# A change to a kernel

A Trainium2 kernel in raw Bass. Each change is traced through the code before it is run; then its result is given, and at the end why.

## The inputs

From the reference program:

~~~python
D_MODEL = 1024
BATCH = 1
SEQ = 256
DEPTH = 1
HGRN_EXPAND = 128
HGRN_WIDTH = D_MODEL
HGRN_HEADS = HGRN_WIDTH // HGRN_EXPAND
HGRN_HEAD_V = HGRN_WIDTH // HGRN_HEADS
HGRN_CHUNK = 16
POOL_WINDOWS = (2, 4, 8, 16)
POOL_GROUPS = len(POOL_WINDOWS)
POOL_WIDTH = D_MODEL
POOL_GROUP_DIM = POOL_WIDTH // POOL_GROUPS
D_FF = 4 * D_MODEL
IN_COLS = 4 * HGRN_WIDTH + POOL_WIDTH + 2 * D_MODEL
DEEPNORM_ALPHA = (2.0 * DEPTH) ** 0.25
DEEPNORM_BETA = (8.0 * DEPTH) ** -0.25
LN_EPS = 1e-5
RMS_EPS = 1e-6
N_MEM = 256
EPS = 1e-6
NEG = -1e30
ROPE_THETA = 10000.0
MOBA_HEADS = 8
MOBA_HD = 64
MOBA_WIDTH = MOBA_HEADS * MOBA_HD
MOBA_BLOCK = 256
MOBA_TOPK = 3
Q_CHUNK = 128
GMLP_GROUPS = 8
GMLP_GD = 64
GMLP_WIDTH = GMLP_GROUPS * GMLP_GD
GMLP_CHUNK = 128
N_BRANCH = 2
IN_COLS_2 = 3 * MOBA_WIDTH + 2 * GMLP_WIDTH + N_BRANCH * D_MODEL
XA_HEADS = 4
XA_HD = 128
XA_WIDTH = XA_HEADS * XA_HD
PEER_HEADS = 8
PEER_NKEYS = 128
PEER_N = PEER_NKEYS * PEER_NKEYS
PEER_DQ = 256
def setup_inputs(seed=0):
    out = dict(first_inputs(seed))
    for name, value in second_inputs(seed + 1).items():
        if name != "x":
            out[name + "_2"] = value
    return out
def setup_inputs(seed=0):
    import zlib
    import numpy as np
    out = dict(_drawn_inputs(seed))
    spreads = {}
    factors = {'lb_logits': 3.216,
     'hgrn_norm_g': 3.805,
     'norm_mix_g_2': 4.353,
     'gmlp_norm_g_2': 6.915,
     'norm_xa_g_2': 8.0,
     'norm_mem_g_2': 8.0,
     'norm_ffn_g_2': 27.84,
     'final_g_2': 31.91}
    for name, (base, spread) in spreads.items():
        noise = np.random.default_rng([zlib.crc32(name.encode()), seed]).standard_normal(out[name].shape)
        drawn = base * np.exp(spread * noise) if base else spread * noise
        out[name] = __import__('jax').numpy.asarray(drawn.astype(out[name].dtype))
    for name, factor in factors.items():
        out[name] = (out[name] * factor).astype(out[name].dtype)
    return out
~~~

## The kernel

This version passes the check below. Parts that the changes do not touch are left out, as marked.

~~~python
from contextlib import ExitStack
import numpy as np
import concourse.bass as bass
import concourse.mybir as mybir
P = 128
T = 256
MT = T // P
D = 1024
DC = D // P
HEADS = 8
CH = 16
NCH = T // CH
# ... lines 13 to 17 left out
PH, NK, TOPK = 8, 128, 16
# ... lines 19 to 35 left out
BLOCK, RING, GROUPS = {}, {}, {}
# ... lines 37 to 41 left out
WIDE, WBLOCKS = {}, {}
_w = 0
for _n, _k in [("i", 2), ("wo", 2), ("down", 8), ("wo2", 2), ("xo", 1)]:
    WIDE[_n], WBLOCKS[_n] = _w, _k
# ... lines 46 to 82 left out
        self.eng, self.sem, self.n, self.dyn = eng, sem, 0, 0
        self.met = None
    def do(self, ins):
        ins.then_inc(self.sem, 1)
        self.n += 1
    def sync(self):
        self.wait(self.sem, self.dyn + self.n)
# ... lines 90 to 113 left out
def build(nc, weights, vecs, consts, xT, x, mem, rows, gws, gbs, subkeys, experts, out):
    ctx = ExitStack()
    with ctx:
# ... lines 117 to 131 left out
        def sem(name):
            return ctx.enter_context(nc.semaphore(name))
# ... lines 134 to 138 left out
        ident, ones = C("ident"), C("ones")
        raw = [unit(f"raw{s}", s, [P, DC, 256]) for s in range(4)]
        w_lo = [unit(f"w_lo{s}", s, [P, DC, 256], F32R) for s in range(4)]
        w_hi = [unit(f"w_hi{s}", 4 + s, [P, DC, 256], F32R) for s in range(4)]
# ... lines 143 to 145 left out
        opA, opB = pair("opA", 8, DC), pair("opB", 10, DC)
        both_C = unit("both_C", 12, [P, 2, DC, T], F32R)
        opC = both_C[:, 0, :, :], both_C[:, 1, :, :]
        XF = unit("XF", 14, [P, DC, T])
# ... lines 150 to 172 left out
        XR = unit("XR", 23, [P, MT, D])
# ... lines 174 to 199 left out
        MA = unit("MA", 9, [P, DC, T])
# ... lines 201 to 205 left out
        H4 = unit("H4", 10, [P, DC, T])
        PQW = {j: unit(f"PQW{j}", u, [P, DC, 256])
# ... lines 208 to 215 left out
        for n, u in enumerate((1, 2, 5, 6, 12)):
# ... lines 217 to 230 left out
        R = {u: unit(f"R{u}", u, [P, 2 * D]) for u in sorted(_uses)}
# ... lines 232 to 234 left out
        YO = unit("YO", 17, [P, MT, D])
# ... lines 236 to 252 left out
        coef = small("coef", [P, 2, TOPK])
# ... lines 254 to 265 left out
        psum = ctx.enter_context(nc.psum_tensor("ps", [P, 8, 512], F32))
        def bank(r):
            return psum[:, r % 2, :]
        def aux(a):
            return psum[:, 2 + a % 2, :]
# ... lines 271 to 277 left out
        def aux_bank(name, j):
            if name == "h4Ta":
                return psum[:, 4 + j, :]
            if name == "ln1T" and j >= 2:
                return psum[:, 4 + j, :]
            return psum[:, 2 + j, :] if name in TURNED and j >= 2 else aux(AUX[name] + j)
        def up_banks(s):
            return psum[:, 4 + 2 * (s % 2):6 + 2 * (s % 2), :]
# ... lines 286 to 288 left out
        def wait_query(eng, j, m):
            if m:
                eng.wait_ge(gemm_done, half_end(PQ0 + j))
            else:
                eng.wait_ge(half_done, 5 + j)
            return bank(RING["pq"] + QUERIES.index((j, m)))[:, 0:T]
        raw_ready = [sem(f"raw_ready{s}") for s in range(4)]
# ... lines 296 to 301 stand in the diff
        wide_drained = sem("wide_drained")
        aux_drained = [sem(f"aux_drained{s}") for s in range(2)]
        small_in, vec_in, x_in, xr_in, mem_in = sem("small_in"), sem("vec_in"), [sem("x_in0"), sem("x_in1")], sem("xr_in"), sem("mem_in")
        rows_in, gml_in, sk_in, rows2_in = (
            sem("rows_in"), sem("gml_in"), sem("sk_in"), sem("rows2_in"))
        dve_step, act_step, pool_step = sem("dve_step"), sem("act_step"), sem("pool_step")
        lb_diff, lb_exp = sem("lb_diff"), sem("lb_exp")
# ... lines 309 to 335 left out
        fin_x, fin_sq, fin_ms, fin_sd, fin_r, fin_y, fin_z, stored = (
            sem("fin_x"), sem("fin_sq"), sem("fin_ms"), sem("fin_sd"), sem("fin_r"), sem("fin_y"),
            sem("fin_z"), sem("stored"))
        def group(eng, stage, j):
            eng.wait_ge(gemm_done, group_end(stage, j))
            return bank(RING[stage] + j)
        def drain(ins, stage, j):
            ins.then_inc(drained[(RING[stage] + j) % 2], 1)
        def wait_drained(eng, stage, j):
            r = RING[stage] + j
            eng.wait_ge(drained[r % 2], r // 2 + 2)
        def wide(eng, stage, n):
            eng.wait_ge(gemm_done, half_end(BLOCK[stage] + WBLOCKS[stage] * (n // 2 + 1) - 1))
            return psum[:, 4 + n, :]
        def wait_wide(eng, stage, n):
            eng.wait_ge(wide_drained, WIDE[stage] + n)
# ... lines 352 to 354 left out
        def has_hi(eng, name, j):
            eng.wait_ge(split_hi, SPLIT[name] + j + 1)
        def has_lo(eng, name, j):
            eng.wait_ge(split_lo, SPLIT[name] + j + 1)
# ... lines 359 to 382 left out
        def wait_row(eng, it, k):
            if not isinstance(it, int):
                n = LOOPED[0] * TOPK + k
                eng.wait_ge(row_in[UNIT_OF[n]], (it - LOOPED[0]) * 16 + 16 * NTH[n])
                return R[UNIT_OF[n]]
            n = it * TOPK + k
            eng.wait_ge(row_in[UNIT_OF[n]], 16 * NTH[n])
            return R[UNIT_OF[n]]
# ... lines 391 to 394 left out
        def _(sp):
            def load_x(h):
                sp.dma_start(XF[:, 4 * h:4 * h + 4, :], xT[:, 4 * h:4 * h + 4, :]).then_inc(x_in[h], 16)
            def load(b, s, after=None):
                if after is not None:
                    sp.wait_ge(gemm_done, after)
                sp.dma_start(raw[s][:, :, :].rearrange("p a b -> p (a b)"),
# ... lines 402 to 418 stand in the diff
                    load(i * 4 + (4 + s), s, i * 8 + half_end(s))
            def load_query(j):
                sp.dma_start(PQW[j][:, :, :].rearrange("p a b -> p (a b)"), weights[PQ0 + j]
                             ).then_inc(pq_in[j], 16)
            load(BLOCK["xq"] + 1, (BLOCK["xq"] + 1) % 4, half_end(BLOCK["wo2"] + 1))
            sp.wait_ge(m2_ready, 4)
            load_query(2)
            load_query(3)
            for j in range(2):
                load(BLOCK["xo"] + j, (BLOCK["xo"] + j) % 4, half_end(BLOCK["wo2"] + 2 + j))
            load_query(6)
            load_query(7)
            for j in range(2):
# ... lines 432 to 442 stand in the diff
            def take(s, ready):
                pe.wait_ge(lo_ready, ready)
                return w_hi[s], w_lo[s]
            def free_bank(r):
                pe.wait_ge(drained[r % 2], r // 2 + 1)
            def parts(w, op):
                return ((w[0], op[1]), (w[1], op[0]), (w[0], op[0]))
            def across(dst, w, op, ks, first=True, last=True, k0=0):
                for c in range(2):
                    for i in ks:
                        for n, (a, b) in enumerate(parts(w, op)):
                            mm = pe.matmul(dst[:, c * T:(c + 1) * T], a[:, i, c * P:(c + 1) * P],
                                           b[:, k0 + i, :],
                                           start=(first and c == 0 and i == ks[0] and n == 0),
                                           stop=(last and i == ks[-1] and n == 2),
                                           skip_group_check=True)
                return mm
            def down(dst, w, op, ks, first=True, last=True, k0=0):
                for m in range(MT):
                    for i in ks:
                        for n, (a, b) in enumerate(parts(w, op)):
                            mm = pe.matmul(dst[:, m * 256:(m + 1) * 256],
                                           b[:, k0 + i, m * P:(m + 1) * P], a[:, i, :],
                                           start=(first and m == 0 and i == ks[0] and n == 0),
                                           stop=(last and i == ks[-1] and n == 2),
                                           skip_group_check=True)
                return mm
            def halves_of(kind, dst, s, op, ready, need=None, first=True, last=True, k0=0, mid=None):
                for h in range(2):
# ... lines 472 to 474 left out
                    if need:
                        has_lo(pe, *need[h])
                    kind(dst, w, op, range(4 * h, 4 * h + 4), first and h == 0, last and h == 1, k0
                         ).then_inc(gemm_done, 1)
            def one(stage, j, op, kind, need=None, mid=None):
                r, b = RING[stage] + j, BLOCK[stage] + j
                free_bank(r)
                halves_of(kind, bank(r), b % 4, op, half_end(b, 0), need, mid=mid)
            def query(j, m, hs=(0, 1)):
                i, b = QUERIES.index((j, m)), PQ0 + j
                r = RING["pq"] + i
                w = raw[b % 4] if j < 2 else PQW[j]
                for h in hs:
                    if h == 0:
                        free_bank(r)
                        pe.wait_ge(*((raw_ready[b % 4], 16 * (b // 4 + 1)) if j < 2 else (pq_in[j], 16)))
                    if j == 0:
                        wait_aux(pe, ("h4Ta", "h4Tb")[m], h)
                    for c in range(2):
                        for k in range(4 * h, 4 * h + 4):
                            mm = pe.matmul(bank(r)[:, c * P:(c + 1) * P], w[:, k, c * P:(c + 1) * P],
                                           H4[:, k, m * P:(m + 1) * P], start=(c == 0 and k == 0),
                                           stop=(k == 7), skip_group_check=True)
                    if m:
                        mm.then_inc(gemm_done, 1)
# ... lines 500 to 511 left out
            def wide_groups(stage, op, name=None, mid=None):
                for g in range(2):
                    if mid and g == 1:
                        mid()
                    for k in range(WBLOCKS[stage]):
                        b = BLOCK[stage] + WBLOCKS[stage] * g + k
                        for h in range(2):
                            w = take(b % 4, half_end(b, h))
                            if name and g == 0:
                                has_lo(pe, name, 2 * k + h)
                            for m in range(MT):
                                for i in (2 * h, 2 * h + 1):
                                    for n, (a, o) in enumerate(parts(w, op)):
                                        mm = pe.matmul(
                                            psum[:, 4 + 2 * g + m, :], o[:, 4 * k + i, m * P:(m + 1) * P],
# ... lines 527 to 529 left out
                                            skip_group_check=True)
# ... lines 531 to 533 left out
                            mm.then_inc(gemm_done, 1)
            def first_of(name):
                return ((name, 1), (name, 3))
            def halves(stage, j, op, kind, need=None):
                b = BLOCK[stage] + j
                for h in range(2):
                    r = RING[stage] + 2 * j + h
                    w = take(b % 4, half_end(b, h))
                    if need and h == 0:
                        has_lo(pe, need, 1)
                    free_bank(r)
                    kind(bank(r), w, op, range(4 * h, 4 * h + 4), k0=-4 * h).then_inc(gemm_done, 1)
            def free_aux(name, j=0):
                a = AUX[name] + j
                if name == "h4Ta":
                    wait_wide(pe, "xo", 1 + j)
# ... lines 550 to 552 left out
            def transposes(name, j, pieces):
                dst = free_aux(name, j)
                for n, src in enumerate(pieces):
                    mm = pe.transpose(dst[:, n * P:(n + 1) * P], src, ident)
                mm.then_inc(aux_done, 1)
            def to_across(name, src, j):
                transposes(name, j, [src[:, m, c * P:(c + 1) * P] for c in (2 * j, 2 * j + 1)
                                     for m in range(MT)])
            pe.wait_ge(zeros_in, 1)
# ... lines 562 to 568 stand in the diff
                one("q", j, opA, across)
            wide_groups("i", opA)
            def ke_turn(n):
                m, q = n // 2, n % 2
                if n == 0:
                    pe.wait_ge(small_in, 16)
                    pe.wait_ge(ke2_ready, 1)
                transposes("kT", n, [KE2[:, 4 * q + h, m * P:(m + 1) * P] for h in range(4)])
            def scores(n):
                m, q = n // 2, n % 2
                dst = free_aux("sc", n)
                for h in range(4):
                    t = slice(m * P, (m + 1) * P)
# ... lines 582 to 584 left out
            def cross(n):
                m, q = n // 2, n % 2
                dst = free_aux("sx", n)
                for h in range(4):
                    t = slice(m * P, (m + 1) * P)
# ... lines 590 to 592 left out
            def intra(q):
# ... lines 594 to 596 left out
                for h in range(4 * q, 4 * q + 4):
                    dst = psum[:, 4 + h // 2, (h % 2) * T:(h % 2 + 1) * T]
                    for m in range(MT):
                        mm = pe.matmul(dst[:, m * P:(m + 1) * P], VN[:, m, h, :], PT[:, m, h, :],
                                       start=(h % 2 == 0 and m == 0), stop=True,
                                       skip_group_check=True)
                mm.then_inc(intra_done, 1)
            def before(c):
# ... lines 605 to 608 left out
                for h in range(HEADS):
                    t0 = (h % 2) * T + c * PAIR
                    mm = pe.matmul(psum[:, 4 + h // 2, t0:t0 + PAIR], S[:, c % 2, h, :],
                                   Q[:, h, c * PAIR:(c + 1) * PAIR], start=False, stop=True,
                                   skip_group_check=True)
                if c == NPAIR - 1:
                    mm.then_inc(o_done, 1)
            def adds(c):
                rows_ = slice(PAIR * (c % 4), PAIR * (c % 4) + PAIR)
                for half in range(2):
                    dst = free_aux("U", 2 * c + half)
                    for h in range(4):
                        mm = pe.matmul(dst[:, h * P:(h + 1) * P], KN[rows_, c // 4, 4 * half + h, :],
                                       VN[rows_, c // 4, 4 * half + h, :], start=True, stop=True)
                    mm.then_inc(aux_done, 1)
            one("pv", 0, opA, across)
            ke_turn(0)
            ke_turn(1)
            one("pv", 1, opA, across)
            ke_turn(2)
            ke_turn(3)
            one("pv", 2, opA, across)
            scores(0)
            scores(1)
            one("pv", 3, opA, across)
            scores(2)
            scores(3)
            one("og", 0, opA, across)
            cross(0)
            cross(1)
            one("og", 1, opA, across)
            cross(2)
            cross(3)
            one("og", 2, opA, across)
# ... lines 643 to 645 left out
            for n in range(1, NPAIR):
                st, j = [("og", 3), ("ga", 0), ("ga", 1), ("ga", 2), ("ga", 3), ("gb", 0),
                         ("gb", 1)][n - 1]
                one(st, j, opA, across, mid=lambda: before(n))
                if n < NPAIR - 1:
                    adds(n)
            one("gb", 2, opA, across)
# ... lines 653 to 660 left out
            one("gb", 3, opA, across, mid=lambda: head_sums(1).then_inc(aux_done, 1))
            def pool_groups(h):
                b = BLOCK["pool"]
                w = take(b % 4, half_end(b, h))
                for g in (2 * h, 2 * h + 1):
                    has_lo(pe, "pooled", g)
                    r = RING["pool"] + g
                    free_bank(r)
                    mm = across(bank(r), w, opB, range(2 * g, 2 * g + 2))
                mm.then_inc(gemm_done, 1)
# ... lines 671 to 701 left out
            def up_block(s, ready, need=None):
                dst = up_banks(s)
                for h in range(2):
# ... lines 705 to 713 left out
                    mm.then_inc(gemm_done, 1)
# ... lines 715 to 757 left out
            def att_values(a):
# ... lines 759 to 762 left out
                for h in range(4):
# ... lines 764 to 766 left out
                    pe.matmul(o, V2[:, 0, vs], ATT[:, h, 0:T], start=True, stop=False,
                              skip_group_check=True)
# ... lines 769 to 808 left out
            def side_half(stage, op, g, m, k, h):
# ... lines 810 to 812 left out
                for i in (2 * h, 2 * h + 1):
                    for n, (a, o) in enumerate(parts(w, op)):
                        mm = pe.matmul(psum[:, 4 + 2 * m + g, :], o[:, 4 * k + i, m * P:(m + 1) * P],
# ... lines 816 to 818 left out
                                       skip_group_check=True)
                if m:
                    mm.then_inc(gemm_done, 1)
# ... lines 822 to 827 left out
            def both_sides(stage, op, name):
                nk = WBLOCKS[stage]
                for k in range(nk):
                    b = BLOCK[stage] + k
                    for h in range(2):
                        w = take(b % 4, half_end(b, h))
                        has_lo(pe, name, 2 * k + h)
                        for m in range(MT):
                            for i in (2 * h, 2 * h + 1):
                                for n, (a, o) in enumerate(parts(w, op)):
                                    mm = pe.matmul(psum[:, 4 + 2 * m, :], o[:, 4 * k + i, m * P:(m + 1) * P],
# ... lines 839 to 841 left out
                                                   skip_group_check=True)
                        mm.then_inc(gemm_done, 1)
# ... lines 844 to 850 left out
            def cross_query(m, pieces):
                r = RING["xq"] + m
                for k, h in pieces:
# ... lines 854 to 864 left out
                    if m:
                        mm.then_inc(gemm_done, 1)
# ... lines 867 to 871 left out
            def cross_scores(m, n):
# ... lines 873 to 875 left out
                for h in (2 * n, 2 * n + 1):
                    mm = pe.matmul(psum[:, 4 + 2 * m + n, (h % 2) * T:(h % 2 + 1) * T],
                                   QX[:, h, m * P:(m + 1) * P], KX[:, h, :], start=True, stop=True)
                mm.then_inc(quad_done, 1)
            def cross_turn(m, n):
                pe.wait_ge(att_p, 3 + 2 * m + n)
                for h in range(2):
                    for s in range(2):
                        mm = pe.transpose(psum[:, 4 + 2 * m + n, (2 * h + s) * P:(2 * h + s + 1) * P],
                                          XS[:, m, 2 * n + h, s * P:(s + 1) * P], ident)
# ... lines 886 to 919 left out
            has_lo(pe, *values_parts(0))
            side("xo", AXo, 0, 0)
            query_turn(1)
            side("xo", AXo, 1, 0)
# ... lines 924 to 935 left out
            has_lo(pe, *values_parts(1))
            side("xo", AXo, 0, 1)
            side("xo", AXo, 1, 1)
# ... lines 939 to 941 left out
            def sums(it, g):
                m = it // 8
                pe.wait_ge(dg_ready, 8 * it + g + 1)
                for k in range(*PICKS[it][g]):
                    rows_ = wait_row(pe, it, k)
                    for n in range(2):
                        mm = pe.matmul(psum[:, 4 + 2 * m + n, :], DIAG[:, k, :],
                                       rows_[:, D + n * 512:D + (n + 1) * 512],
                                       start=(it % 8 == 0 and k == 0), stop=True,
                                       skip_group_check=True)
# ... lines 952 to 973 left out
                    if g == 3:
                        head_scores(*one_)
                    if two_ and g in (3, 4):
                        query(*two_, (g - 3,))
                    if two_ and g == 6:
                        head_scores(*two_)
# ... lines 980 to 1003 stand in the diff
            def evac(stage, j, dst, func, further=True):
                pb = group(act, stage, j)
                drain(act.activation(dst, v3(pb, 2), func), stage, j)
                if further:
                    ahead(BLOCK[stage] + j + 3)
            def hi_of(j, src, op):
                act.activation(two(op, j)[0], src, ACT.Copy).then_inc(split_hi, 1)
            def hi_turned(name, j, op, gain=None):
                pa = batch(act, name, j)
                if gain is None:
                    return act.activation(two(op, j)[0], v3(pa, 2), ACT.Copy).then_inc(split_hi, 1)
                for c in (2 * j, 2 * j + 1):
                    g = vec[:, VEC[gain] + c:VEC[gain] + c + 1]
                    src = pa[:, (c % 2) * T:(c % 2 + 1) * T]
                    ins = act.activation(op[0][:, c, :], src, ACT.Copy, scale=g)
# ... lines 1019 to 1025 stand in the diff
            for j in range(4):
                evac("f", j, FK[:, 2 * j:2 * j + 2, :], ACT.Sigmoid)
            act.wait_ge(f_ready, 1)
            act.activation(KE[:, :, :], FK[:, :, :], ACT.Ln).then_inc(logf_ready, 1)
            for j in range(2):
                evac("q", j, Q[:, 2 * j:2 * j + 2, :], ACT.Silu)
            act.wait_ge(g_ready, 1)
# ... lines 1033 to 1038 left out
            ahead(14)
            for j in range(4):
                evac("pv", j, PV[:, 2 * j:2 * j + 2, :], ACT.Copy)
                for n in (2 * j, 2 * j + 1) if j < 2 else ():
                    pa = batch(act, "kT", n)
                    drain_aux(act.activation(KN[:, n // 2, 4 * (n % 2):4 * (n % 2) + 4, :], v3(pa, 4),
                                             ACT.Copy), "kT", n)
            def after_chunks():
                act.wait_ge(o_done, 1)
                act.activation(SQ[:, :, :, :].rearrange("p h m t -> p (h m t)"),
                               psum[:, 4:8, :].rearrange("p a b -> p (a b)"), ACT.Square
# ... lines 1050 to 1054 left out
            for st_, dst in (("og", OG), ("ga", GA), ("gb", GB)):
# ... lines 1056 to 1058 left out
                for j in range(4):
# ... lines 1060 to 1062 left out
                    if (st_, j) == ("gb", 2):
                        act.wait_ge(o_var, 1)
                        act.activation(st16[:, :], st16[:, :], ACT.Sqrt).then_inc(o_std, 1)
                        has_lo(act, "pooled", 3)
                        act.dma_start(XR[:, :, :], x.rearrange("(m p) d -> p m d", p=P)
# ... lines 1068 to 1076 left out
            ahead(31)
            st.sync()
            act.activation(mrs[:, :], msq[:, :], ACT.Copy).then_inc(mem_sq, 1)
# ... lines 1080 to 1082 left out
            for j in range(4):
                ahead(31 + j)
                act.wait_ge(m_ready, j + 1)
                hi_of(j, AM[:, j], opA)
            for j in range(4):
                hi_turned("memT", j, opB, "memg")
                ahead(35 + min(j, 1))
            ahead(BLOCK["wo"] + 5)
            act.wait_ge(ln_var, 1)
            act.activation(rst[:, :], rst[:, :], ACT.Sqrt).then_inc(ln_std, 1)
            ahead(BLOCK["wo"] + 6)
            for j in range(4):
                act.wait_ge(ln_op, j + 1)
                hi_of(j, LT[:, j % 2], opC)
                if j == 1:
                    evac("xka", 0, KX[:, 0:2, :], ACT.Copy, further=False)
                    ahead(BLOCK["up"] + 2)
            r0, b0 = RING["up"], BLOCK["up"]
            with act.Fori(0, 4) as i:
                for s in range(4):
                    act.wait_ge(gemm_done, i * 8 + half_end(b0 + s))
                    act.activation(US[:, s % 2], up_banks(s)[:, :, 0:T], ACT.Copy).then_inc(up_copied, 1)
                    b = b0 + s + 3
                    upper(b % 4, i * 16 + 16 * (b // 4 + 1), halves_=(0,))
# ... lines 1107 to 1111 left out
                    act.activation(HT[0][:, bass.ds(i * 8 + 2 * s, 2), :], RL[:, s % 2], ACT.Square
                                   ).then_inc(split_hi, 1)
                    upper(b % 4, i * 16 + 16 * (b // 4 + 1), halves_=(1,))
            split_to[0] += 16
            ahead(BLOCK["down"] + 4)
            act.wait_ge(x_res, 2)
            act.dma_start(LNR[:, :, :], rows[2:4, :].partition_broadcast(P)).then_inc(rows_in, 16)
            ahead(BLOCK["xkb"])
# ... lines 1120 to 1126 left out
            def scaled(n):
                act.wait_ge(rms_rst, n)
                act.activation(XN[:, 1, :], XR[:, 1, :], ACT.Copy, scale=rst[:, 1:2]).then_inc(rms_z, 1)
            act.wait_ge(gemm_done, half_end(BLOCK["down"] + 15))
# ... lines 1131 to 1167 left out
            def turned(a, n, src, dst):
                act.wait_ge(quad_done, n)
                act.activation(dst, src, ACT.Copy).then_inc(att_t, 1)
# ... lines 1171 to 1201 left out
            for j in range(4):
# ... lines 1203 to 1206 left out
                else:
                    act.wait_ge(gemm_done, half_end(BLOCK["ma"] + 1))
                    act.dma_start(LNR[:, :, :], rows[5:7, :].partition_broadcast(P)).then_inc(rows2_in, 16)
            ahead(BLOCK["wo2"] + 3)
            act.wait_ge(gemm_done, half_end(BLOCK["gm"] + 1))
            act.dma_start(SK[:, :, :], subkeys).then_inc(sk_in, 16)
            xq, xo = BLOCK["xq"], BLOCK["xo"]
# ... lines 1214 to 1225 left out
            def hi_side(m, q):
                act.activation(opB[0][:, 4 * q:4 * q + 4, m * P:(m + 1) * P],
                               v3(batch(act, *norm_turn(m, q)), 4), ACT.Copy).then_inc(split_hi, 1)
            def cross_rows(m):
                if m:
                    act.wait_ge(gemm_done, half_end(xq + 1))
# ... lines 1232 to 1234 left out
                drain(act.activation(QN[:, m, :], bank(RING["xq"] + m), ACT.Copy, scale=rst[:, m:m + 1]),
                      "xq", m)
            def cross_across(m):
                name = ("qTa", "qTb")[m]
                drain_aux(act.activation(QX[:, :, m * P:(m + 1) * P], v3(batch(act, name), 4), ACT.Copy), name)
# ... lines 1240 to 1249 left out
            def cross_turned(m, n):
                act.wait_ge(quad_done, 7 + 4 * m + n)
                act.activation(XT[:, 2 * n:2 * n + 2, :, m * P:(m + 1) * P],
                               psum[:, 4 + 2 * m + n, :].rearrange("p (h s t) -> p h s t", h=2, s=2),
                               ACT.Copy).then_inc(xt_second if n else att_t, 1)
            def values_hi(m):
                act.activation(AXo[0][:, :, m * P:(m + 1) * P], v3(batch(act, ("xpva", "xpvb")[m]), 4),
                               ACT.Copy).then_inc(split_hi, 1)
# ... lines 1258 to 1294 left out
            square_side("xo", 2, 0, 1)
# ... lines 1296 to 1299 left out
            def head_scores(j, m):
                name = scores_of(j, m)
                act.wait_ge(xn_r, 3 + m)
                drain_aux(act.activation(SC[:, m, 2 * j:2 * j + 2, :], v3(batch(act, *name)[:, 0:T], 2),
                                         ACT.Copy, scale=rst[:, m:m + 1]), *name)
# ... lines 1305 to 1313 left out
            def diagonals(it, g):
# ... lines 1315 to 1320 left out
                for k in range(k0, k1):
                    ins = act.activation(DIAG[:, k, :], ident, ACT.Copy, scale=coef[:, par, k:k + 1])
# ... lines 1323 to 1326 left out
            def queries(j, m):
                drain(act.activation(QP[:, :, m * P:(m + 1) * P], v3(wait_query(act, j, m), 2), ACT.Copy),
# ... lines 1329 to 1342 left out
            square_side("xo", 3, 1, 0)
            activate(0, 1)
            square_side("xo", 4, 1, 1)
# ... lines 1346 to 1358 left out
            def square(m, part, cs):
                return act.activation(YO[:, m, cs], XR[:, m, cs], ACT.Square, scale=float(D) ** -0.5,
# ... lines 1361 to 1364 left out
            for it in range(1, 15):
                one_, two_ = pass_queries(it)
                late_ = pass_queries(it - 1)[1] if it > 1 else (0, 1)
                for g in range(8):
# ... lines 1369 to 1381 left out
                    if it == 14 and g == 0:
                        act.wait_ge(fin_x, 1)
                        square(0, 0, slice(0, D)).then_inc(fin_sq, 1)
# ... lines 1385 to 1389 left out
            for part in range(2):
                act.wait_ge(fin_x, 2 + part)
                ins = square(1, part, slice(512 * part, 512 * part + 512))
                if part == 0:
                    st.do(ins)
            ins.then_inc(fin_sq, 1)
# ... lines 1396 to 1401 stand in the diff
            for s in range(2):
                dve.engine_nop().then_inc(drained[s], 1)
            dve.memset(PT[:, 0, 0:2, :], 0.0).then_inc(zeros_in, 1)
            st.do(dve.memset(PT[:, 0, 2:HEADS, :], 0.0))
            st.do(dve.memset(PT[:, 1, :, :], 0.0))
            dve.wait_ge(zeros_in, 1)
            def lower(j, src, op, name):
                has_hi(dve, name, j)
                hi, lo = two(op, j)
                return dve.tensor_tensor(lo, src, hi, ALU.subtract)
# ... lines 1412 to 1416 left out
            def lo_turned(name, batch_, j, op, gain=None):
# ... lines 1418 to 1420 left out
                else:
                    has_hi(dve, name, j)
                    for c in (2 * j, 2 * j + 1):
                        ins = dve.scalar_tensor_tensor(
                            out=op[1][:, c, :], in0=pa[:, (c % 2) * T:(c % 2 + 1) * T],
                            scalar=V(gain, c), in1=op[0][:, c, :], op0=ALU.mult, op1=ALU.subtract)
# ... lines 1427 to 1430 left out
            def low_half(w, ready, h):
                ks = slice(4 * h, 4 * h + 4)
                dve.wait_ge(hi_ready, ready)
                dve.tensor_tensor(w_lo[w][:, ks, :], raw[w][:, ks, :], w_hi[w][:, ks, :],
                                  ALU.subtract).then_inc(lo_ready, 1)
            low_to = [0]
            def ahead_low(b):
                while low_to[0] < min(b, BLOCK["pq"] - 1):
                    low_to[0] += 1
                    for h in range(2):
                        low_half(low_to[0] % 4, half_end(low_to[0], h), h)
# ... lines 1442 to 1452 stand in the diff
            l0, l1 = vec[:, VEC["lb0"]:VEC["lb0"] + 8], vec[:, VEC["lb1"]:VEC["lb1"] + 8]
            st.then(dve.tensor_tensor(lbx[:, :], l0, l1, ALU.max))
            st.do(dve.tensor_tensor(lbd[:, 0:8], l0, lbx[:, :], ALU.subtract))
            dve.tensor_tensor(lbd[:, 8:16], l1, lbx[:, :], ALU.subtract).then_inc(lb_diff, 1)
            dve.wait_ge(lb_exp, 1)
            st.then(dve.tensor_tensor(lb[:, :], lbd[:, 0:8], lbd[:, 8:16], ALU.add))
            st.then(dve.reciprocal(lb[:, :], lb[:, :]))
            st.then(dve.tensor_tensor(lb[:, :], lb[:, :], lbd[:, 0:8], ALU.mult))
            st.then(dve.tensor_scalar(lbx[:, :], lb[:, :], -1.0, 1.0, ALU.mult, ALU.add))
            for j in range(4):
                ahead_low(2 + j)
                wait_drained(dve, "f", j)
                for h in (2 * j, 2 * j + 1):
                    ins = dve.tensor_scalar(FK[:, h, :], FK[:, h, :], lbx[:, h:h + 1], lb[:, h:h + 1],
                                            ALU.mult, ALU.add)
# ... lines 1468 to 1473 left out
            def values(j):
                g, m = j // 2, j % 2
                dve.tensor_copy(VN[:, m, 4 * g:4 * g + 4, :], v3(wide(dve, "i", j), 4)
                                ).then_inc(wide_drained, 1)
            for h in range(HEADS):
                ins = dve.tensor_tensor_scan(G[:, h, :], C("reset"), KE[:, h, :], 0.0, ALU.mult, ALU.add)
# ... lines 1480 to 1483 left out
            st.then(dve.tensor_scalar(FK[:, :, :], FK[:, :, :], -1.0, 1.0, ALU.mult, ALU.add))
# ... lines 1485 to 1487 left out
            dve.tensor_tensor(ke4, g4[:, :, CH - 1:CH].broadcast_to([P, HEADS * NCH, CH]), g4,
                              ALU.subtract).then_inc(kd_ready, 1)
# ... lines 1490 to 1508 left out
            for q in range(2):
                hs = slice(4 * q, 4 * q + 4)
# ... lines 1511 to 1540 left out
            for q in range(2):
                hs = slice(4 * q, 4 * q + 4)
# ... lines 1543 to 1548 left out
            def state(c):
                par = c % 2
                ahead_low(20 + c)
                for half in range(2):
                    a = AUX["U"] + 2 * c + half
# ... lines 1554 to 1616 left out
            drain_aux(dve.tensor_tensor(DG[:, :, :], ident.rearrange("p (a b) -> p a b", a=1)
# ... lines 1618 to 1674 left out
            def norm(stage, n):
                for j in range(4):
# ... lines 1677 to 1689 left out
                    dve.scalar_tensor_tensor(out=xs, in0=xs, scalar=ALPHA, in1=sums_,
                                             op0=ALU.mult, op1=ALU.add).then_inc(wide_drained, 1)
# ... lines 1692 to 1697 left out
                dve.tensor_scalar(rst[:, :], mv[:, :, 1], LN_EPS, None, ALU.add).then_inc(ln_var, 1)
# ... lines 1699 to 1706 left out
                if stage == "down":
                    for m in range(MT):
                        dve.scalar_tensor_tensor(
                            out=XR[:, m, :], in0=XR[:, m, :], scalar=rst[:, m:m + 1], in1=LNR[:, 1, :],
                            op0=ALU.mult, op1=ALU.add).then_inc(x_new, 1)
# ... lines 1712 to 1743 left out
            with st.loop(0, 4, 4) as i:
                for s in range(4):
# ... lines 1746 to 1750 left out
                    dve.wait_ge(split_hi, i * 4 + (SPLIT["h"] + s + 1))
                    dve.wait_ge(split_lo, i * 4 + (SPLIT["h"] + s))
                    st.then(dve.tensor_tensor(RQ[:, s % 2], RL[:, s % 2], RL[:, s % 2], ALU.mult))
                    cs = bass.ds(i * 8 + 2 * s, 2)
# ... lines 1755 to 1763 left out
            def rms(n):
# ... lines 1765 to 1767 left out
                dve.tensor_scalar(rst[:, :], ssq[:, :, 0] if n == 1 else rst[:, :], 1.0 / D, RMS_EPS,
                                  ALU.mult, ALU.add).then_inc(rms_ms, 1)
# ... lines 1770 to 1784 left out
            for stage, dst in (("q2", QR), ("k2", KR)):
                for j in range(2):
# ... lines 1787 to 1791 left out
                    drain(dve.tensor_tensor(dst[:, j, 1, :], R1[:, 1, :], R2[:, 0, :], ALU.add), stage, j)
# ... lines 1793 to 1879 left out
            def residual_side(stage, n, m, g):
                if stage == "wo2" and g == 0:
                    dve.wait_ge(gemm_done, half_end(BLOCK["wo2"] + 1))
                elif m:
                    dve.wait_ge(gemm_done, half_end(BLOCK["wo2"] + 3 if stage == "wo2" else BLOCK["xo"] + g))
# ... lines 1885 to 1887 left out
                dve.tensor_tensor(xs, xs, psum[:, 4 + 2 * m + g, :], ALU.add).then_inc(wide_drained, 1)
                wait_wide(dve, stage, n)
            def gain_side(row, m, g):
                cs = slice(512 * g, 512 * g + 512)
                dve.tensor_tensor(XN[:, m, cs], XR[:, m, cs], LNR[:, row, cs], ALU.mult).then_inc(xn_gain, 1)
# ... lines 1893 to 1899 left out
            def lo_side(m, q):
# ... lines 1901 to 1903 left out
                drain_aux(dve.tensor_tensor(opB[1][sl], v3(pa, 4), opB[0][sl], ALU.subtract), *norm_turn(m, q))
# ... lines 1905 to 1923 left out
            def values_lo(m):
# ... lines 1925 to 1928 left out
                drain_aux(dve.tensor_tensor(AXo[1][:, :, ts], v3(pa, 4), AXo[0][:, :, ts], ALU.subtract), name)
# ... lines 1930 to 1932 left out
            xq, xo = BLOCK["xq"], BLOCK["xo"]
# ... lines 1934 to 1968 left out
            residual_side("xo", 2, 0, 1)
# ... lines 1970 to 2004 left out
            def top_c(it, more=True):
                b16 = [P, 16, 16]
                st.do(dve.tensor_copy(tif[:, :, :], ti[:, :, :]))
                st.then(dve.tensor_tensor(
                    cand[:, :, :], tv[:, 0, :].rearrange("p (a b) -> p a b", b=1).broadcast_to(b16),
                    tv[:, 1, :].rearrange("p (a b) -> p a b", a=1).broadcast_to(b16), ALU.add))
# ... lines 2011 to 2020 left out
            def top_e_(it, ks=slice(0, 16)):
                st.then(dve.tensor_scalar(cp[:, 1, ks], cp[:, 0, ks], 15, None, ALU.bitwise_and))
                st.then(dve.tensor_scalar(cp[:, 0, ks], cp[:, 0, ks], 4, None, ALU.logical_shift_right))
                st.then(dve.tensor_copy(cpf[:, :, ks], cp[:, :, ks]))
# ... lines 2025 to 2032 left out
            def index(it, ks):
                dve.scalar_tensor_tensor(out=row_of(IDX, it)[:, ks], in0=ef[:, 0, ks], scalar=float(NK), in1=ef[:, 1, ks],
                                         op0=ALU.mult, op1=ALU.add).then_inc(idx_ready, 1)
            def top_g(it):
                st.then(dve.tensor_reduce(ef[:, :, :].rearrange("p q a -> p (q a)"), eq3, AX, ALU.add))
                index(it, slice(0, 16))
            def top_decode(it, ks):
                top_e_(it, ks)
                b8 = [P, 8, 16]
                for q in range(2):
                    st.do(dve.tensor_tensor(
                        eq0[:, q, ks, :], C("iota").rearrange("p (a b) -> p a b", a=1).broadcast_to(b8),
                        cpf[:, q, ks].rearrange("p (a b) -> p a b", b=1).broadcast_to(b8), ALU.is_equal))
                st.sync()
                for q in range(2):
                    st.do(dve.tensor_tensor(
                        eq0[:, q, ks, :], eq0[:, q, ks, :],
                        tif[:, q, :].rearrange("p (a b) -> p a b", a=1).broadcast_to(b8), ALU.mult))
                st.sync()
                for q in range(2):
                    st.do(dve.tensor_reduce(ef[:, q, ks], eq0[:, q, ks, :], AX, ALU.add))
                st.sync()
                index(it, ks)
# ... lines 2056 to 2059 left out
            def dot_rows(it, g):
                m, par = half_and_column(it)
                for k in range(*picks(it, g)):
                    rows_ = wait_row(dve, it, k)
                    dve.tensor_tensor_reduce(
                        out=rows_[:, 0:D], in0=rows_[:, 0:D], in1=XN[:, m, :], scale=1.0,
                        scalar=0.0, op0=ALU.mult, op1=ALU.add,
                        accum_out=dots[:, par, k:k + 1]).then_inc(dot_done, 1)
            def coefs(it, g):
                ks, par = slice(*picks(it, g)), half_and_column(it)[1]
# ... lines 2070 to 2078 stand in the diff
            st.then(dve.max_index(cp[:, 0, 0:8], cv[:, 0:8], cflat))
            top_decode(0, slice(0, 8))
            values_lo(1)
            st.then(dve.match_replace(sW[:, :], cv[:, 0:8], cflat, LOWEST))
            top_d(0, False)
            top_decode(0, slice(8, 16))
            top_h(0)
# ... lines 2086 to 2088 left out
            residual_side("xo", 3, 1, 0)
            coefs(0, 0)
            dot_rows(0, 1)
            residual_side("xo", 4, 1, 1)
# ... lines 2093 to 2206 left out
                st.met = None
            for g in range(8):
                dot_rows(14, g)
                if g == 1:
                    dve.wait_ge(fin_sq, 1)
                    dve.tensor_scalar(rst[:, 0:1], ssq[:, 0, 0:1], RMS_EPS, None, ALU.add).then_inc(fin_ms, 1)
# ... lines 2213 to 2219 stand in the diff
                    st.then(dve.reciprocal(rst[:, 0:1], rst[:, 0:1]))
                    dve.scalar_tensor_tensor(out=YO[:, 0, :], in0=XR[:, 0, :], scalar=rst[:, 0:1],
                                             in1=LNR[:, 0, :], op0=ALU.mult, op1=ALU.mult).then_inc(fin_y, 1)
            last = len(PICKS[15]) - 1
            for g in range(last + 1):
                dot_rows(15, g)
# ... lines 2226 to 2238 stand in the diff
            dve.wait_ge(fin_sq, 2)
            dve.tensor_scalar(rst[:, 1:2], ssq[:, 1, 0:1], ssq[:, 1, 1:2], RMS_EPS, ALU.add, ALU.add
                              ).then_inc(fin_ms, 1)
            dve.wait_ge(fin_x, 3)
            st.do(dve.tensor_tensor(XN[:, 1, halves_[1]], XR[:, 1, halves_[1]], LNR[:, 0, halves_[1]], ALU.mult))
            dve.wait_ge(fin_sd, 2)
# ... lines 2245 to 2247 left out
            dve.tensor_scalar(YO[:, 1, 0:512], XN[:, 1, 0:512], rst[:, 1:2], None, ALU.mult).then_inc(fin_y, 1)
        @block.gpsimd
        def _(pool):
# ... lines 2251 to 2253 left out
            def free_slot(n):
# ... lines 2255 to 2258 left out
                elif OPENED[n][1] is not None:
                    pool.wait_ge(gemm_done, OPENED[n][1])
# ... lines 2261 to 2272 left out
def kernel(**inputs):
# ... lines 2274 to 2285 left out
    c = lambda n: slice(n * 1024, (n + 1) * 1024)
# ... lines 2287 to 2302 left out
    weights = np.concatenate(pieces)
    assert weights.shape[0] == NBLOCKS
# ... lines 2305 to 2313 left out
    put("ident", np.eye(P))
# ... lines 2315 to 2330 left out
    arrays = {
        "weights": weights, "vecs": vecs, "consts": con,
# ... lines 2333 to 2345 left out
~~~

## The check

Each version is built for the chip and then run in the instruction-level simulator with its race detector on. The run must end, and the outputs must be finite and agree with the reference within bounds. A version can fail by a data race, a semaphore race, a deadlock, NaN or inf, wrong values, a read of memory that it has not written, or a refusal by the build. The simulator fills memory that was never written with NaN and refuses most reads of bytes that still belong to an earlier tile. The race detector takes semaphore waits and drains, with what follows from them, as order. Queue order serves between TensorE's matmuls and transposes, except in the row-tile case below; on another engine it does not order a compute instruction's write after an earlier compute instruction's read, whatever the distance. It also counts as data races, when nothing orders them, two engines on one PSUM bank and 32-partition quadrant, reads included; two matmuls from different row tiles of one tiling mode into one bank and quadrant; and two Pool instructions in which different Q7 cores both read or both write the same 16 partitions, the cores being counted from each operand's start partition. A wait on an engine's compute instruction covers its earlier compute instructions. Most reads of SBUF or PSUM bytes last written under another tensor's name are refused, padding included.

## Change 1, to the kernel above

~~~diff
--- before.py
+++ after.py
@@ -296,6 +296,7 @@
         hi_ready, lo_ready = sem("hi_ready"), sem("lo_ready")
         split_hi, split_lo = sem("split_hi"), sem("split_lo")
         first_in, gemm_done = sem("first_in"), sem("gemm_done")
+        first_hi, first_lo, second_in = sem("first_hi"), sem("first_lo"), sem("second_in")
         zeros_in, rows_first = sem("zeros_in"), sem("rows_first")
         drained = [sem(f"drained{s}") for s in range(2)]
         aux_done = sem("aux_done")
@@ -402,17 +403,18 @@
                              weights[b] if isinstance(b, int) else
                              weights[bass.ds(b, 1)].rearrange("a p n -> (a p) n")
                              ).then_inc(raw_ready[s], 16)
+            def load_half(b, h, signal):
+                sp.dma_start(raw[b][:, 4 * h:4 * h + 4, :].rearrange("p a b -> p (a b)"),
+                             weights[b][:, 1024 * h:1024 * h + 1024]).then_inc(signal, 16)
             load_x(0)
-            half = DC // 2 * 256
-            sp.dma_start(raw[0][:, 0:4, :].rearrange("p a b -> p (a b)"), weights[0][:, 0:half]
-                         ).then_inc(first_in, 16)
-            sp.dma_start(raw[0][:, 4:8, :].rearrange("p a b -> p (a b)"), weights[0][:, half:]
-                         ).then_inc(raw_ready[0], 16)
+            load_half(0, 0, first_in)
             load_x(1)
+            load_half(0, 1, raw_ready[0])
+            load_half(1, 0, second_in)
+            load_half(1, 1, raw_ready[1])
             sp.dma_start(vec[:, :], vecs).then_inc(vec_in, 16)
-            load(1, 1)
+            load(2, 2)
             sp.dma_start(con[:, :], consts).then_inc(small_in, 16)
-            load(2, 2)
             load(3, 3)
             with sp.Fori(0, BLOCK["xq"] // 4) as i:
                 for s in range(4):
@@ -432,11 +434,10 @@
                 load(PQ0 + j, (PQ0 + j) % 4, half_end(BLOCK["xq"] + j))
                 load_query(4 + j)
             sp.wait_ge(fin_y, 1)
+            wait_row(sp, 15, 15)
             sp.dma_start(out[0:P, :], YO[:, 0, :]).then_inc(stored, 16)
             sp.wait_ge(fin_y, 2)
             sp.dma_start(out[P:2 * P, 0:512], YO[:, 1, 0:512]).then_inc(stored, 16)
-            sp.wait_ge(fin_z, 1)
-            sp.dma_start(out[P:2 * P, 512:D], YO[:, 1, 512:D]).then_inc(stored, 16)
             sp.wait_ge(stored, 48)
         @block.tensor
         def _(pe):
@@ -562,7 +563,16 @@
             for n in range(11):
                 pe.matmul(psum[:, 7, 0:T], PT[:, 0, 0, :], PT[:, 0, 0:2, :].rearrange("p a b -> p (a b)"),
                           start=True, stop=True, skip_group_check=True)
-            one("f", 0, opA, across, (("x", 0), ("x", 1)))
+            free_bank(RING["f"])
+            for p in range(4):
+                if p % 2 == 0:
+                    pe.wait_ge(first_lo, p // 2 + 1)
+                    has_lo(pe, "x", p // 2)
+                else:
+                    pe.wait_ge(lo_ready, p // 2 + 1)
+                mm = across(bank(RING["f"]), (w_hi[0], w_lo[0]), opA, (2 * p, 2 * p + 1), p == 0, p == 3)
+                if p % 2:
+                    mm.then_inc(gemm_done, 1)
             for j in range(1, 4):
                 one("f", j, opA, across)
             for j in range(4):
@@ -980,24 +990,40 @@
             for it in range(7, 15):
                 for g in range(8):
                     sums(it, g)
+                    if it == 9 and g == 0:
+                        pe.wait_ge(wide_drained, WIDE["xo"] + 4)
+                        for n in range(2):
+                            pe.matmul(psum[:, 6 + n, :], ident, XR[:, 1, 512 * n:512 * n + 512],
+                                      start=False, stop=True, skip_group_check=True)
             for g in range(len(PICKS[15]) - 1):
                 sums(15, g)
         @block.scalar
         def _(act):
             st = Steps(act, act_step)
-            def upper(s, in_at, first=False, halves_=(0, 1)):
+            def upper(s, in_at, halves_=(0, 1)):
                 for h in halves_:
-                    if h or not first:
-                        act.wait_ge(raw_ready[s], in_at)
-                    else:
-                        act.wait_ge(first_in, 16)
+                    act.wait_ge(raw_ready[s], in_at)
                     act.activation(w_hi[s][:, 4 * h:4 * h + 4, :], raw[s][:, 4 * h:4 * h + 4, :],
                                    ACT.Copy).then_inc(hi_ready, 1)
-            split_to = [-1]
+            def upper_quarter(p):
+                ks = slice(2 * p, 2 * p + 2)
+                act.activation(w_hi[0][:, ks, :], raw[0][:, ks, :], ACT.Copy
+                               ).then_inc(hi_ready if p % 2 else first_hi, 1)
+            for h in range(2):
+                ks = slice(4 * h, 4 * h + 4)
+                act.wait_ge(x_in[h], 16)
+                act.activation(opA[0][:, ks, :], XF[:, ks, :], ACT.Copy).then_inc(split_hi, 1)
+                act.wait_ge(*((raw_ready[0], 16) if h else (first_in, 16)))
+                upper_quarter(2 * h)
+                upper_quarter(2 * h + 1)
+            act.wait_ge(second_in, 16)
+            act.activation(w_hi[1][:, 0:4, :], raw[1][:, 0:4, :], ACT.Copy).then_inc(hi_ready, 1)
+            upper(1, 16, halves_=(1,))
+            split_to = [1]
             def ahead(b):
                 while split_to[0] < min(b, BLOCK["pq"] - 1):
                     split_to[0] += 1
-                    upper(split_to[0] % 4, 16 * (split_to[0] // 4 + 1), split_to[0] == 0)
+                    upper(split_to[0] % 4, 16 * (split_to[0] // 4 + 1))
             def upper_half(b, h):
                 split_to[0] = b
                 upper(b % 4, 16 * (b // 4 + 1), halves_=(h,))
@@ -1019,7 +1045,6 @@
                     if c % 2 == 0:
                         st.do(ins)
                 ins.then_inc(split_hi, 1)
-            ahead(1)
             act.wait_ge(lb_diff, 1)
             act.activation(lbd[:, :], lbd[:, :], ACT.Exp).then_inc(lb_exp, 1)
             ahead(2)
@@ -1396,6 +1421,8 @@
             last_root(1)
             act.wait_ge(fin_r, 1)
             act.activation(YO[:, 1, 512:D], XN[:, 1, 512:D], ACT.Copy, scale=rst[:, 1:2]).then_inc(fin_z, 1)
+            act.wait_ge(fin_z, 1)
+            act.dma_start(out[P:2 * P, 512:D], YO[:, 1, 512:D]).then_inc(stored, 16)
         @block.vector
         def _(dve):
             st = Steps(dve, dve_step)
@@ -1442,11 +1469,17 @@
             for h in range(2):
                 ks = slice(4 * h, 4 * h + 4)
                 dve.wait_ge(x_in[h], 16)
-                dve.tensor_copy(opA[0][:, ks, :], XF[:, ks, :]).then_inc(split_hi, 1)
                 dve.wait_ge(split_hi, h + 1)
                 dve.tensor_tensor(opA[1][:, ks, :], XF[:, ks, :], opA[0][:, ks, :], ALU.subtract
                                   ).then_inc(split_lo, 1)
-                low_half(0, h + 1, h)
+                for p in (2 * h, 2 * h + 1):
+                    kq = slice(2 * p, 2 * p + 2)
+                    if p % 2 == 0:
+                        dve.wait_ge(first_hi, h + 1)
+                    else:
+                        dve.wait_ge(hi_ready, h + 1)
+                    dve.tensor_tensor(w_lo[0][:, kq, :], raw[0][:, kq, :], w_hi[0][:, kq, :], ALU.subtract
+                                      ).then_inc(lo_ready if p % 2 else first_lo, 1)
             ahead_low(1)
             dve.wait_ge(vec_in, 16)
             V = lambda n, c: vec[:, VEC[n] + c:VEC[n] + c + 1]
@@ -2070,9 +2103,6 @@
                 dve.wait_ge(gelu_done, it * 8 + (g + 1))
                 dve.tensor_tensor(coef[:, par, ks], act_d[:, par, ks], row_of(GW, it)[:, ks], ALU.mult
                                   ).then_inc(coef_ready, 1)
-            def added(m, cs):
-                return dve.tensor_tensor(XR[:, m, cs], XR[:, m, cs], psum[:, 4 + 2 * m:6 + 2 * m, :].rearrange(
-                    "p a b -> p (a b)")[:, cs], ALU.add)
             top_a(0)
             top_b(0)
             top_c(0, False)
@@ -2213,7 +2243,8 @@
                 coefs(14, g)
                 if g == 0:
                     dve.wait_ge(up_done, 128)
-                    added(0, slice(0, D)).then_inc(fin_x, 1)
+                    dve.tensor_tensor(XR[:, 0, :], XR[:, 0, :], psum[:, 4:6, :].rearrange("p a b -> p (a b)"),
+                                      ALU.add).then_inc(fin_x, 1)
                 if g == 3:
                     dve.wait_ge(rows2_in, 32)
                     dve.wait_ge(fin_sd, 1)
@@ -2226,13 +2257,10 @@
                 coefs(15, g)
             dve.wait_ge(up_done, 255)
             halves_ = (slice(0, 512), slice(512, D))
-            for cs in halves_:
-                st.do(added(1, cs))
             dve.wait_ge(coef_ready, 8 * 15 + last + 1)
-            st.sync()
-            for cs in halves_:
+            for n, cs in enumerate(halves_):
                 dve.scalar_tensor_tensor(out=XR[:, 1, cs], in0=R[UNIT_OF[255]][:, D + cs.start:D + cs.stop],
-                                         scalar=coef[:, 1, 15:16], in1=XR[:, 1, cs],
+                                         scalar=coef[:, 1, 15:16], in1=psum[:, 6 + n, :],
                                          op0=ALU.mult, op1=ALU.add).then_inc(fin_x, 1)
             dve.wait_ge(fin_x, 2)
             st.do(dve.tensor_tensor(XN[:, 1, halves_[0]], XR[:, 1, halves_[0]], LNR[:, 0, halves_[0]], ALU.mult))
~~~

### Trace

1. Hunks in the diff's order.
- Semaphores `first_hi`, `first_lo` and `second_in` are added.
- SP start: `load_half` loads blocks 0 and 1 as halves into `raw[0]`, `raw[1]`, and the order of `vec`, `con` and block 2 changes.
- SP tail: `wait_row(sp, 15, 15)` is added; the third store leaves SP.
- PE start: `one("f", 0, ...)` becomes four quarters into the bank of `RING["f"]`.
- PE late: at `it == 9`, `g == 0`, `ident` times `XR[:, 1]` is added into banks 6 and 7.
- ACT start: ACT writes `opA[0]`, four quarters of `w_hi[0]` and both halves of `w_hi[1]`; `split_to` starts at 1 and `ahead(1)` goes.
- ACT tail: ACT issues the third store.
- DVE start: the copy into `opA[0]` goes; `w_lo[0]` is made by quarters.
- DVE tail: `added` goes; the last `scalar_tensor_tensor` takes `psum[:, 6 + n, :]` as `in1`.

2. Loads. `1024 * h` equals the old `half` of 4*256, and `raw[b][:, 4h:4h+4, :]` flattens to 1024 columns. After the start `first_in`, `second_in`, `raw_ready[0]` and `raw_ready[1]` each hold 16. Block 4 then brings `raw_ready[0]` to 32, which is 16 * (4 // 4 + 1). Can `raw_ready[1] >= 16` let someone read the first half of block 1 too early? ACT waits `second_in` for it, then `raw_ready[1]` inside `upper(1, 16, halves_=(1,))`. DVE reads `raw[1]` only after `hi_ready` 3 and 4, which follow those waits. That closes it.

3. ACT first trips.
- h=0: `x_in[0]`, `opA[0]` chunks 0-3, `split_hi` 1; `first_in`; p=0 gives `first_hi` 1, p=1 gives `hi_ready` 1.
- h=1: `split_hi` 2; `raw_ready[0]` 16; p=2 gives `first_hi` 2, p=3 gives `hi_ready` 2.
- Block 1: `hi_ready` 3 and 4.

`ahead(2)` then raises `split_to` to 2 and calls `upper(2, 16)`, so no block is skipped or repeated. The parameter `first` disappears from `upper`; the printed callers pass `halves_` by keyword, so no positional argument is misread.

4. DVE first trips. For h=0 it waits `x_in[0]` and `split_hi` 1, writes `opA[1]` (`split_lo` 1), then p=0 on `first_hi` 1 gives `first_lo` 1 and p=1 on `hi_ready` 1 gives `lo_ready` 1. For h=1 the same counts are 2. `ahead_low(1)` starts at block 1 with `hi_ready` 3 and 4, matching step 3. Could `split_hi` be met by different increments? The DVE increment was removed with its copy and ACT makes both first ones in order, so the total stays two for "x".

5. PE quarters. p=0 waits `first_lo` 1 and the first `split_lo`; p=1 waits `lo_ready` 1; p=2 waits `first_lo` 2 and the second `split_lo`; p=3 waits `lo_ready` 2. The quarters are chunks 0-1, 2-3, 4-5 and 6-7. `gemm_done` rises at p=1 and p=3, to 1 and 2, as the two halves did.

6. Does the accumulation survive four calls of `across`? `first` is true only at p=0, so one `start` occurs, on c=0, i=0, n=0. The Trainium skill's PSUM page says that such a matmul clears the written bits of the whole bank over its quadrants. The c=1 columns therefore overwrite first and then add, and all later quarters add. `ks` is a tuple, for which `ks[0]` and `ks[-1]` work. `free_bank(RING["f"])` keeps the bank wait that `one` made.

7. Is reuse of `raw[0]`, `w_hi[0]` and `XF` still ordered? Load 4 waits `gemm_done` 2. That follows `lo_ready` 2, hence all DVE quarter subtractions; those follow `hi_ready` 2, hence ACT's four quarter reads. ACT's new read of `XF` is followed by `split_hi`, on which DVE waits before PE can complete the group. Later writers behind `gemm_done` are covered.

8. New matmuls: are operands and order right? `ident` is [128,128] and `XR[:, 1, 512n:512n+512]` is [128,512], giving 512 fp32 columns, one bank. Both are in SBUF. `ident` already serves fp32 transposes, and `XR` is made by the same default `unit` call as `raw` and `H4`, which `query` multiplies. ident.T @ XR equals XR. Banks 6 and 7 were opened by `sums(8, 0)`, where `it % 8 == 0 and k == 0`; at it=9 `start=False` adds on set bits. No further start comes there until the end, since `it % 8 == 0` holds next at 16.

9. Is `XR[:, 1]` final by then? `residual_side("xo", 3, 1, 0)` and `("xo", 4, 1, 1)` write its halves and each increments `wide_drained`. `wait_wide(..., n)` uses `WIDE[stage] + n`, so `WIDE["xo"] + 4` is the fourth. DVE does them around row 0's coefficients, long before iteration 9, so no cycle arises. The removed `added(1)` read the same `XR` later, so the value is equal unless an unprinted line writes it in between; the printed ones do not.

10. DVE tail. The wait `up_done >= 255` lies after increments of sums from iteration 15, later in PE order than the `XR` read, and a wait on an engine's compute instruction covers its earlier compute instructions. Thus overwriting `XR[:, 1, cs]` is ordered after PE's reads, and banks 6 and 7 have no PE writer left: `sums` stops before the last group. `in0` is the SBUF row, `in1` is the single PSUM tensor, `scalar` is a [P,1] SBUF pointer; the Trainium skill's PSUM page allows one PSUM tensor input on VectorE. Bank 6 holds columns 0-511 and bank 7 the rest, matching `halves_`.

11. The removed `st.sync()` protected the two `added` writes, which are gone too. `coef` is still protected by the `coef_ready` wait. `fin_x` still reaches 1, 2, 3; ACT's squares wait 2 and 3. `XN[:, 1]` is rewritten after DVE waits `fin_x` 2, which covers its earlier dot reads. Steps counts its own increments, so two fewer `st.do` calls leave no surplus wait.

12. Can the SP tail stall? `wait_row(sp, 15, 15)` waits `row_in[UNIT_OF[255]]` for `16 * NTH[255]`, the count DVE needs for row 255. Row 255 is the last gather, so no later increment meets it. The printed gather path takes `pool.wait_ge(gemm_done, ...)` and nothing from SP's stores.

13. Third store. ACT writes `YO[:, 1, 512:D]`, increments `fin_z`, waits for it, and only then issues the DMA. The issue is HWDGE, legal from ACT. `stored` receives 16 three times and SP waits for 48, the full total. The DMA page warns that a partial count on a shared semaphore proves nothing; a full total has no such gap.

14. Three more semaphores stand against the 256 on the core, of which some are reserved; the full list is left out, but the printed names fall short. No tile is added. The riskiest access is PE's read of `XR[:, 1]` against DVE's final overwrite, closed by `dve.wait_ge(up_done, 255)`; its input is closed by the `WIDE["xo"] + 4` wait. No fault remains in the printed lines, so the forecast is that the version passes, with some doubt over left-out lines.

Verdict before the run: it passes the check (chance of passing: 90 in 100).

### Result

The version passed the check. It also gave the right result on a Trainium2 chip.

## Why change 1 passed

A near version failed with a semaphore race:

~~~text
SemaphoreRace: Activation (I-6115) increments semaphore 106:split_hi from 1 to 2 and is not ordered after DVE (I-7819)'s wait for it >= 1, which can be met by DVE (I-7817) (incremented it to 1) and also by this update: on hardware the wait may pass after either.
~~~

From that version to this one:

~~~diff
--- before.py
+++ after.py
@@ -1010,12 +1010,11 @@
                 act.activation(w_hi[0][:, ks, :], raw[0][:, ks, :], ACT.Copy
                                ).then_inc(hi_ready if p % 2 else first_hi, 1)
-            act.wait_ge(first_in, 16)
-            upper_quarter(0)
-            upper_quarter(1)
-            act.wait_ge(x_in[1], 16)
-            act.activation(opA[0][:, 4:8, :], XF[:, 4:8, :], ACT.Copy).then_inc(split_hi, 1)
-            act.wait_ge(raw_ready[0], 16)
-            upper_quarter(2)
-            upper_quarter(3)
+            for h in range(2):
+                ks = slice(4 * h, 4 * h + 4)
+                act.wait_ge(x_in[h], 16)
+                act.activation(opA[0][:, ks, :], XF[:, ks, :], ACT.Copy).then_inc(split_hi, 1)
+                act.wait_ge(*((raw_ready[0], 16) if h else (first_in, 16)))
+                upper_quarter(2 * h)
+                upper_quarter(2 * h + 1)
             act.wait_ge(second_in, 16)
             act.activation(w_hi[1][:, 0:4, :], raw[1][:, 0:4, :], ACT.Copy).then_inc(hi_ready, 1)
@@ -1471,6 +1470,4 @@
                 ks = slice(4 * h, 4 * h + 4)
                 dve.wait_ge(x_in[h], 16)
-                if h == 0:
-                    dve.tensor_copy(opA[0][:, ks, :], XF[:, ks, :]).then_inc(split_hi, 1)
                 dve.wait_ge(split_hi, h + 1)
                 dve.tensor_tensor(opA[1][:, ks, :], XF[:, ks, :], opA[0][:, ks, :], ALU.subtract
~~~

The near version broke at `split_hi`, whose first two increments stand for the two halves of `opA[0]`. DVE waits `dve.wait_ge(split_hi, h + 1)` and then subtracts `opA[0][:, ks, :]` from `XF`, so a count of 1 must mean that chunks 0-3 are written.

The near version split the copies. DVE copied half 0 under `if h == 0:` and incremented; ACT copied half 1 and incremented, after waiting only for `first_in` and `x_in[1]`. Nothing there put ACT's increment behind DVE's wait for 1 or behind DVE's own increment. The message says this: ACT I-6115 raises `split_hi` from 1 to 2, unordered with DVE I-7819's wait for >= 1, which I-7817 can also meet. The instruction lines are likely ACT's `opA[0][:, 4:8, :]` copy, DVE's `tensor_copy`, and the first trip's wait.

The passing version makes both increments on ACT, in the loop `for h in range(2):`, half 0 before half 1. The first increment is then the only one that can take the count to 1, and the second takes it to 2. DVE's two waits each have one meaning.

The deciding rule comes from the message: a wait must not be meetable by different unordered increments. On hardware, its words are that the wait may pass after either.

The trace in hindsight. Step 4 decided it: it asked whether different increments could meet the `split_hi` wait and closed this by both copies standing on ACT in order. Several steps rested partly on left-out lines, among them step 9 on there being no unprinted write to `XR[:, 1]` after the residuals, step 10 on where `up_done` is incremented, step 12 on the order of gathers behind `row_in`, and step 14 on the full number of semaphores. The pass settles these for the simulator, and the correct result on the chip agrees for that run. The recounts hold: `hi_ready` reaches 4 after block 1, `first_hi` and `first_lo` reach 2, `stored` reaches 48, and iteration 9 adds into banks 6 and 7.

To carry over. When a copy that signals a counting semaphore is moved between engines, check that all increments able to meet one wait are ordered; splitting two halves of one count between ACT and DVE, with the second increment ordered neither after the wait for 1 nor after the first increment, leaves that wait with two possible sources.
